# A change to a kernel

A Trainium2 kernel in Tile for eight cores. Each change is traced through the code before it is run; then its result is given, and at the end why.

## The inputs

From the reference program:

~~~python
D_MODEL = 1024
BATCH = 1
SEQ = 256
DEPTH = 1
DEC_BATCH = 1
DEC_SEQ = 256
PAST_LEN = 128
GRID_W = 64
NA_HEADS = 8
NA_HEAD_DIM = 64
NA_WIDTH = NA_HEADS * NA_HEAD_DIM
NA_ROWS = 8
NA_COLS = 16
NA_KEY_COLS = 2 * NA_COLS
SG_WIDTH = 512
SG_GROUPS = 4
SG_GROUP_DIM = SG_WIDTH // SG_GROUPS
SG_CHUNK = 128
CV_WIDTH = 512
CV_KERNEL = 31
IN_WIDTH = 3 * NA_WIDTH + 2 * SG_WIDTH + 2 * CV_WIDTH
SPLIT_POINTS = (NA_WIDTH, 2 * NA_WIDTH, 3 * NA_WIDTH, 3 * NA_WIDTH + SG_WIDTH,
                3 * NA_WIDTH + 2 * SG_WIDTH, 3 * NA_WIDTH + 2 * SG_WIDTH + CV_WIDTH)
N_BRANCH = 3
N_EXPERTS = 16
N_GROUPS = 4
EXPERTS_PER_GROUP = N_EXPERTS // N_GROUPS
TOP_K = 2
EXPERT_FF = 512
ALPHA = (2 * DEPTH) ** 0.25
BETA = (8 * DEPTH) ** -0.25
LN_EPS = 1e-5
NEG_INF = -1e30
kernel_name = "hybrid_na_sgmlp_conv_moe_encoder"
~~~

The reference program's inputs, by name, type and shape, before any split over the cores:

~~~text
x_prompt: bfloat16 [1, 256, 1024]
x_sample: bfloat16 [1, 256, 1024]
emb_ln_g: bfloat16 [1024]
emb_ln_b: bfloat16 [1024]
w_in: bfloat16 [1, 1024, 3584]
b_in: bfloat16 [1, 3584]
w_gate: bfloat16 [1, 1024, 3072]
b_gate: bfloat16 [1, 3072]
rpb: bfloat16 [1, 8, 15, 31]
w_a_o: bfloat16 [1, 512, 1024]
sg_ln_g: bfloat16 [1, 512]
sg_ln_b: bfloat16 [1, 512]
w_s: bfloat16 [1, 4, 128, 128]
b_s: bfloat16 [1, 4, 128]
w_b_o: bfloat16 [1, 512, 1024]
conv_w: bfloat16 [1, 31, 512]
conv_b: bfloat16 [1, 512]
cv_ln_g: bfloat16 [1, 512]
cv_ln_b: bfloat16 [1, 512]
w_c_o: bfloat16 [1, 512, 1024]
w_o: bfloat16 [1, 1024, 1024]
b_o: bfloat16 [1, 1024]
ln1_g: bfloat16 [1, 1024]
ln1_b: bfloat16 [1, 1024]
w_router: bfloat16 [1024, 16]
b_router: bfloat16 [16]
w_e1: bfloat16 [1, 16, 1024, 512]
w_e3: bfloat16 [1, 16, 1024, 512]
w_e2: bfloat16 [1, 16, 512, 1024]
ln2_g: bfloat16 [1, 1024]
ln2_b: bfloat16 [1, 1024]
~~~

## The kernel

This version passes the check below. Parts that the changes do not touch are left out, as marked.

~~~python
import numpy as np
import ml_dtypes
import concourse.bass as bass
import concourse.tile as tile
from concourse import mybir
from concourse.libnrt import (
    PhysicalAddress,
    get_dma_mask_from_physical,
    logical_to_physical_core_id,
)
from concourse.kernels.custom_comms.operand import DstId, remote_transfer
BF = mybir.dt.bfloat16
F32 = mybir.dt.float32
F16 = mybir.dt.float16
U32 = mybir.dt.uint32
ACT = mybir.ActivationFunctionType
ALU = mybir.AluOpType
AX = mybir.AxisListType
ENG = mybir.EngineType
ALPHA = 2.0 ** 0.25
EPS = 1e-5
NEG = -1e30
# ... lines 23 to 42 left out
def routes(arm, targets, per):
    src = arm.pa.phys
    base = arm.logical - arm.logical % 8
    phys = [
        logical_to_physical_core_id(base + t, arm.node_id_4, trn_type="TRN2")
        for t in targets
    ]
    reach = [get_dma_mask_from_physical(src, p) for p in phys]
    order = sorted(range(len(targets)), key=lambda j: bin(reach[j]).count("1"))
    taken, masks = 0, {}
    for j in order:
        free = reach[j] & ~taken
        mine = [e for e in range(16) if free >> e & 1][:per]
        assert len(mine) == per, (src, phys[j], hex(free))
        masks[j] = mine
        for e in mine:
            taken |= 1 << e
    return [(PhysicalAddress.from_phys(phys[j]), masks[j]) for j in range(len(targets))]
def mask_of(engines):
    return sum(1 << e for e in engines)
def kernel(tc, ins, outs):
    nc = tc.nc
    pe, dve, act, pool, sp = nc.tensor, nc.vector, nc.scalar, nc.gpsimd, nc.sync
    def w(name):
        return ins[name]
# ... lines 68 to 93 left out
    ):
        _n = [0]
        def t(shape, dt=BF, name=None, tag=""):
            _n[0] += 1
            return sb.tile(shape, dt, name=f"{name or 't'}_{_n[0]}", tag=tag)
        def ps(shape, dt=F32, pl=None):
            _n[0] += 1
            return (pl or psA).tile(shape, dt, name=f"ps_{_n[0]}", tag="ps")
        SR = t([128, 8, 8], F32, "SR")
        Fcs = t([128, 4, 512], F16, "Fcs")
        Fa = t([128, 4, 256], F16, "Fa")
        mgr = [t([128, 4, 64], F16, f"mgr{m}") for m in range(2)]
        xat = t([128, 2, 8, 256], F16, "xat")
        xa = [xat[:, n] for n in range(2)]
        fin = t([128, 8, 512], BF, "fin")
        gt = t([64, 8, 3], F32, "gt")
        yrt = t([128, 4096], BF, "yr")
        yr = [
            yrt[:, 8 * a : 8 * a + 8 * n].rearrange("p (r f) -> p r f", r=8)
            for a, n in ((0, 256), (256, 128), (384, 128))
        ]
        big = t([128, 8192], BF, "big")
        cn = t([128, 8, 2], F32, "cn")
        with tc.collective(
            replica_groups=[list(range(8))],
            shared_outs=[SR[:], Fcs[:], Fa[:], mgr[0][:], mgr[1][:], xat[:], gt[:], yrt[:], fin[:], big[:], cn[:]],
            sems=17,
        ) as cc:
            s_t, s_c, s_a, s_m, s_m1, s_x, s_g, s_y0, s_y1, s_f0, s_f1, s_x2, s_y2, s_n, s_z, s_h0, s_h1 = cc.sems
            with tc.manual_schedule():
                CB = t([128, 768], BF, "CB")
                CFb = t([128, 194], BF, "CFb")
                CF = t([128, 194], F32, "CF")
# ... lines 127 to 139 left out
                W = {n: t([128, 8, 128], BF, "W" + n, "W" + n) for n in ("q", "k", "v", "u", "s", "a", "g")}
                Wgt = [t([128, 8, 256], BF, f"Wgt{b}", f"Wgt{b}") for b in range(3)]
                RE = t([16, 128], BF, "RE")
                RA = t([39, 128], BF, "RA")
                RB = t([11, 128], BF, "RB")
                RC = t([16, 128], BF, "RC")
                ROWS = t([14, 512], BF, "ROWS")
# ... lines 147 to 150 left out
                WO = big[:].rearrange("p (k f) -> p k f", k=8)
# ... lines 152 to 156 left out
                def row(name, width=128):
                    a = w(name)
                    a = a[0] if len(a.shape) == 2 else a[:]
                    return a.rearrange("(k p) -> k p", p=width)
                def load_wo(k, n):
                    sp.dma_start(
                        out=WO[:, k : k + n, :],
                        in_=w("w_o")[0, 128 * k : 128 * (k + n), :].rearrange("(k p) f -> p k f", p=128),
                    )
                names = ("emb_ln_g", "emb_ln_b", "b_o", "ln1_g", "ln1_b", "ln2_g", "ln2_b")
                col = {"q": 0, "k": 512, "v": 1024, "u": 1536, "s": 2048, "a": 2560, "g": 3072}
                def load_row(n):
                    j = names.index(n)
                    sp.dma_start(out=ROWS[2 * j : 2 * j + 2, :], in_=row(n, 512))
                def load_x(m):
                    sp.dma_start(out=Wx[m][:], in_=w(f"w_{m}_o")[0].rearrange("(s p) f -> p s f", p=128))
                for arm in tc.SwitchCoreId([ENG.SP], n=128):
                    me = arm.logical % 8
                    i = me % 4
                    xb = w("x_prompt") if me < 4 else w("x_sample")
                    def load_w(n):
                        c0 = col[n] + 128 * i
                        sp.dma_start(
                            out=W[n][:],
                            in_=w("w_in")[0, :, c0 : c0 + 128].rearrange("(k p) f -> p k f", p=128),
                        )
                    def load_t7(h):
                        base = w("rpb")[0, h, 4:11, :]
                        sp.dma_start(
                            out=T7[64 * h : 64 * h + 64, :, :],
                            in_=bass.AP(
                                tensor=base.tensor, offset=base.offset - 48, ap=[[1, 64], [31, 7], [1, 64]]
                            ),
                        )
                    def load_bgate(br):
                        c0 = br * 1024 + 256 * i
                        sp.dma_start(
                            out=RB[2 * br : 2 * br + 2, :],
                            in_=w("b_gate")[0, c0 : c0 + 256].rearrange("(m p) -> m p", p=128),
                        )
                    def load_rb(r_, n):
                        sp.dma_start(out=RB[r_ : r_ + 1, :], in_=w(n)[0] if n == "b_s" else w(n)[:, :])
                    def load_wgt(br):
                        c0 = br * 1024 + 256 * i
                        sp.dma_start(
                            out=Wgt[br][:],
                            in_=w("w_gate")[0, :, c0 : c0 + 256].rearrange("(k p) f -> p k f", p=128),
                        )
                    def load_xo(h):
                        sp.dma_start(
                            out=xo[h * 64 : h * 64 + 64, :],
                            in_=xb[0, 64 * i : 64 * i + 64, h * 512 : h * 512 + 512],
                        )
                    sp.dma_start(out=xin[0][:, 0:512], in_=xb[0, 0:128, 0:512])
                    sp.dma_start(out=xin[0][:, 512:1024], in_=xb[0, 0:128, 512:1024])
                    sp.dma_start(out=xin[1][:], in_=xb[0, 128:256, :])
                    sp.dma_start(out=CB[:], in_=const_bf[:, :])
                    sp.dma_start(out=RE[0:8, :], in_=row("emb_ln_g"))
                    sp.dma_start(out=RE[8:16, :], in_=row("emb_ln_b"))
                    sp.dma_start(out=RA[0:31, :], in_=w("conv_w")[0])
                    load_w("a")
                    sp.dma_start(
                        out=RA[31:38, :],
                        in_=w("b_in")[0, :].rearrange("(s j p) -> j s p", s=7, p=128)[i],
                    )
                    sp.dma_start(out=RA[38:39, :], in_=w("conv_b")[:, :])
                    load_w("g")
                    load_w("s")
                    sp.dma_start(out=wsr[:], in_=w("w_s")[0, 0])
                    load_w("u")
                    load_bgate(0)
                    load_w("q")
                    load_t7(0)
                    load_bgate(1)
                    load_t7(1)
                    load_w("k")
                    load_bgate(2)
                    load_wgt(2)
                    load_rb(6, "cv_ln_g")
                    load_w("v")
                    load_x("c")
                    load_rb(7, "cv_ln_b")
                    load_rb(8, "sg_ln_g")
                    load_xo(0)
                    load_xo(1)
                    sp.dma_start(out=CFb[:], in_=const_f[:, :])
                    load_rb(9, "sg_ln_b")
                    load_rb(10, "b_s")
                    load_row("emb_ln_g")
                    load_row("emb_ln_b")
                def load_e(tiles, name, e, ks=slice(None)):
                    sp.dma_start(
                        out=tiles[e][:, ks], in_=w(name)[0, e].rearrange("(k p) f -> p k f", p=128)[:, ks]
                    )
                def hold(dst, src, eng=pool):
                    eng.tensor_copy(dst, src)
                mhalf = t([128, 4], F32, "mhalf")
                hp = t([128, 286], F16, "hp")
                wz = t([128, 128], BF, "wz")
                dve.memset(wz[:], 0.0)
                pool.memset(mhalf[:], -0.5)
                none8 = t([64, 8], F32, "none8")
                pool.memset(none8[:], -1.0)
                pool.memset(hp[:], 0.0)
                mkb = t([64, 9, 2], BF, "mkb")
                pool.memset(mkb[:], 0.0)
                pool.memset(onf[:], 1.0)
                eps1 = t([128, 1], F32, "eps1")
                pool.memset(eps1[:], EPS)
                epsc = t([128, 2], F32, "epsc")
                pool.memset(epsc[:, 0:1], 0.0)
                pool.memset(epsc[:, 1:2], EPS * 512.0)
                def rstd_of(var_ap, n):
                    ve = t([128, n], F32, "ve")
                    dve.tensor_scalar(ve[:], var_ap, EPS, None, op0=ALU.add)
                    r = t([128, n], F32, "rstd")
                    pool.tensor_tensor(r[:], ve[:], mhalf[:, 0:n], op=ALU.pow)
                    return r
                def pick(lo, n, rows):
                    return ident[0:rows, lo : lo + 1].broadcast_to([rows, n])
                def warm(n, wide=False):
                    pw = ps([128, 512])
                    for _ in range(n):
                        if wide:
                            pe.matmul(pw[:], lhsT=wz[:], rhs=CB[:, 0:512], start=True, stop=True)
                        else:
                            pe.matmul(pw[:, 0:128], lhsT=wz[:], rhs=wz[:], start=True, stop=True)
                def proj(n):
                    o = ps([128, 256])
                    for j, k in enumerate((0, 1, 5, 2, 6, 3, 7, 4)):
                        pe.matmul(o[:], lhsT=W[n][:, k, :], rhs=xT[:, k, :], start=(j == 0), stop=(j == 7))
                    return o
                def send_quad(*sends):
                    for arm in tc.SwitchCoreId([ENG.Pool], n=128):
                        me = arm.logical % 8
                        q0 = me // 4 * 4
                        to = routes(arm, [q0 + j for j in range(4)], 4)
                        for src, dst, sem in sends:
                            cc.remote_dma_fused(
                                [
                                    remote_transfer(
                                        dst_ids=[DstId(rid=pa.rid, pnc=pa.pnc)],
                                        dma_engine_mask=mask_of(en),
                                        remote_sem=sem.sem,
                                        src=src(j),
                                        dst=dst[:, me % 4, :],
                                    )
                                    for j, (pa, en) in enumerate(to)
                                ]
                            )
                def arrived(dst, sem, inc=16):
                    cc.wait_inc(sem, inc, acquire=[dst])
                def pair_sum(pq, part, j, n):
                    pe.matmul(pq[:], lhsT=pairavg, rhs=part, start=(j == 0), stop=(j == n - 1))
                def rstd_pair(pq):
                    m = t([128, 1], F32)
                    dve.tensor_copy(m[:], pq[:, 0:1])
                    ve = t([128, 1], F32)
                    dve.scalar_tensor_tensor(
                        ve[:], m[:], m[:], pq[:, 1:2], op0=ALU.mult, op1=ALU.subtract, reverse1=True
                    )
                    r = t([128, 1], F32)
                    pool.tensor_tensor(r[:], ve[:], mhalf[:, 0:1], op=ALU.pow)
                    return m, r
                def sum_sq(src, dst):
                    junk = t([128, 512], BF, "junk", "xg_")
                    act.activation(junk[:, 0 : src.shape[-1]], src, ACT.Square, accum_out=dst)
                hv = {}
                def spread(n, scale=1.0, pool_=None):
                    j = names.index(n)
                    ph = ps([128, 512], F32, pool_ or psB)
                    for h in range(2):
                        pe.matmul(
                            ph[64 * h : 64 * h + 64, :], lhsT=pick(2 * j + h, 64, 14), rhs=ROWS[:],
                            start=True, stop=True,
                        )
                    hv[n] = t([128, 512], F32, n, f"hv{j % 5}")
                    act.activation(hv[n][:], ph[:], ACT.Copy, scale=scale)
                warm(48)
                ident16 = t([128, 128], F16, "ident16")
# ... lines 337 to 346 left out
                def x_stats(T, h):
                    dve.bn_stats(st0[T][:, h, :], xin[T][:, h * 512 : h * 512 + 512])
                def x_rstd(T):
                    dve.bn_aggr(mv0[T][:], st0[T][:])
                    return rstd_of(mv0[T][:, 1:2], 1)
                def x_norm(T, r):
                    dve.tensor_scalar(
                        xh[T][:], xin[T][:], mv0[T][:, 0:1], r[:], op0=ALU.subtract, op1=ALU.mult
                    )
# ... lines 356 to 358 left out
                def x_transpose(T):
                    ts = slice(T * 128, T * 128 + 128)
                    for k in (4, 5, 6, 7, 0, 1, 2, 3) if T == 0 else (0, 1, 2, 3, 5, 6, 7, 4):
                        if k < 4:
                            dst = tpA[:, k, ts]
                        elif T == 0:
                            dst = tpB[0][:, k - 4, :]
                        else:
                            dst = tpD[:] if k == 4 else tpB[1][:, k - 5, :]
                        pe.transpose(dst, xh[T][:, k * 128 : k * 128 + 128], ident16[:])
                def x_drain_act(T):
                    for k in range(4 + T, 8):
                        act.activation(
                            xT[:, k, T * 128 : T * 128 + 128], tpB[T][:, k - 4 - T, :], ACT.Identity,
                            bias=embb[:, k : k + 1], scale=embg[:, k : k + 1],
                        )
                def x_drain_dve():
                    for k in range(5):
                        dve.tensor_scalar(
                            xT[:, k, :] if k < 4 else xT[:, k, 128:256], tpA[:, k, :] if k < 4 else tpD[:],
                            embg[:, k : k + 1], embb[:, k : k + 1], op0=ALU.mult, op1=ALU.add,
                        )
# ... lines 381 to 390 left out
                PA = t([128, 39], F32, "PA")
# ... lines 392 to 397 left out
                x_drain_dve()
                pool.tensor_copy(idf[:], ident)
                cw = PA[:, 0:31]
                bcf = PA[:, 31:38]
                bq8 = t([128, 1], F32, "bq8")
                bg2 = t([128, 1], F32, "bg2")
                pool.tensor_scalar(bg2[:], bcf[:, 6:7], 0.5, None, op0=ALU.mult)
                pool.tensor_scalar(bq8[:], bcf[:, 0:1], 0.125, None, op0=ALU.mult)
                NP = 21
                dg = yrt[:, 0 : NP * 128].rearrange("p (k c) -> p k c", c=128)
                for k in range(NP):
                    if k % 3 == 2:
                        pool.tensor_scalar(dg[:, k, :], ident, cw[:, k : k + 1], None, op0=ALU.mult)
                    elif k % 4 == 0:
                        act.mul(dg[:, k, :], ident, cw[:, k : k + 1])
                    else:
                        dve.tensor_scalar(dg[:, k, :], ident, cw[:, k : k + 1], None, op0=ALU.mult)
                pool.tensor_tensor(
                    T7[:], T7[:], maskn.unsqueeze(1).broadcast_to([128, 7, 64]), op=ALU.add
                )
                pa_ = proj("a")
                pg_ = proj("g")
                thg = t([128, 256], F32, "thg")
                act.activation(thg[:], pg_[:], ACT.Tanh, bias=bg2[:], scale=0.5)
                ah = t([128, 256], F32, "ah")
                dve.tensor_scalar(ah[:], pa_[:], bcf[:, 5:6], 0.5, op0=ALU.add, op1=ALU.mult)
# ... lines 424 to 437 left out
                gvT = t([128, 256], F16, "gvT")
                act.activation(gvT[:], pvs[:], ACT.Gelu_apprx_tanh, bias=bcf[:, 4:5], scale=1.0)
                gv = t([128, 2, 128], F16, "gv")
                ST = t([128, 4, 2], F32, "ST")
                def own_stats(j, src):
                    st = t([128, 6], F32)
                    dve.bn_stats(st[:], src)
                    return lambda: dve.bn_aggr(ST[:, j, :], st[:])
                pc = [ps([128, 128]) for _ in range(2)]
# ... lines 447 to 459 left out
                ug = t([128, 256], F32, "ug")
                act.activation(ug[:], pu[:], ACT.Gelu_apprx_tanh, bias=bcf[:, 3:4], scale=1.0)
                for T in range(2):
                    for j in range(2):
# ... lines 464 to 486 left out
                )
                cc.wait_inc(s_t, inc, acquire=[SR[:]])
                hold(Wgt[0][0:1, 0, 0:1], ST[0:1, 0, 0:1])
                hold(Wgt[1][0:1, 0, 0:1], ST[0:1, 0, 0:1])
# ... lines 491 to 509 left out
                def gate_part(br, m):
                    pz = ps([128, 256])
                    def part(lo, hi):
                        for k in range(lo, hi):
                            pe.matmul(
                                pz[:], lhsT=Wgt[br][:, k, m * 128 : m * 128 + 128], rhs=xT[:, k, :],
                                start=(k == 0), stop=(k == 7),
                            )
                    j = br * 2 + m
                    def drain():
                        act.activation(tg[:, br, m, :], pz[:], ACT.Tanh, bias=PH[:, j : j + 1], scale=0.5)
                    return part, drain
                def gate_mm(br, m):
                    part, drain = gate_part(br, m)
                    part(0, 8)
                    return drain
# ... lines 526 to 528 left out
                PB = t([128, 11], F32, "PB")
# ... lines 530 to 553 left out
                P_ = {}
                rsum = t([128, 4], F32, "rsum")
                def soft(T, h):
                    s_ = scs[T, h]
                    nm = t([128, 1], F32)
                    dve.tensor_reduce(nm[:], s_[:], axis=AX.X, op=ALU.max, negate=True)
                    Pe = t([128, 256], F16)
                    j = TH.index((T, h))
                    act.activation(
                        Pe[:], s_[:], ACT.Exp, bias=nm[:], scale=1.0, accum_out=rsum[:, j : j + 1]
                    )
                    P_[T, h] = Pe
                TH = [(0, 0), (0, 1), (1, 0), (1, 1)]
                for T in range(2):
                    scores(T)
                PH = t([128, 8], F32, "PH")
# ... lines 570 to 590 left out
                RR = t([128, 128], F32, "RR")
# ... lines 592 to 633 left out
                def normalise(h):
                    dve.reciprocal(rinv[:, 2 * h : 2 * h + 2], rsum[:, 2 * h : 2 * h + 2])
                    for j in (2 * h, 2 * h + 1):
                        Pb[TH[j]] = t([128, 256], F16)
                        dve.tensor_scalar(Pb[TH[j]][:], P_[TH[j]][:], rinv[:, j : j + 1], None, op0=ALU.mult)
# ... lines 639 to 660 left out
                for T in range(2):
# ... lines 662 to 667 left out
                    PT = t([128, 2, 2, 128], F16)
# ... lines 669 to 754 left out
                PC = t([128, 16], F32, "PC")
# ... lines 756 to 787 left out
                pq1 = psB.tile([128, 2], F32, name="pq1", tag="ps")
# ... lines 789 to 807 left out
                pl = psA.tile([64, 16], F32, name="plog", tag="ps")
                def logits(n):
                    for c in ((0,), (1, 2, 3))[n]:
                        for h in range(2):
                            pe.matmul(
                                pl[:], lhsT=y1T[:, c, h * 64 : h * 64 + 64], rhs=wrg[:, h * 4 + c, :],
                                start=(c == 0 and h == 0), stop=(c == 3 and h == 1),
                            )
                def turn(n):
                    ptr = ps([128, 2, 128])
                    for c in range(2):
                        pe.transpose(ptr[:, c, :], y1[:, (2 * n + c) * 128 : (2 * n + c) * 128 + 128], identf)
                    (act.copy if n else dve.tensor_copy)(y1T[:, 2 * n : 2 * n + 2, :], ptr[:])
# ... lines 821 to 835 left out
                def send_x(n):
                    yc = t([128, 256], F16, f"yc{n}")
                    dve.tensor_scalar(
                        yc[:], y1[:, n * 256 : n * 256 + 256], m1, r1[:], op0=ALU.subtract, op1=ALU.mult
                    )
                    sem = (s_x, s_x2)[n]
                    inc = cc.remote_dma_broadcast_einops(xa[n], yc[:], remote_sem=sem, repeat="R p f -> S p R f")
                    return xa[n], sem, inc
# ... lines 844 to 884 left out
                )
                inc = cc.remote_dma_broadcast_einops(gt[:], gate[:], remote_sem=s_g, rearrange="R p S f -> S p R f")
                sent1 = send_x(1)
                arrived(gt[:], s_g, inc)
                arrived(*sent0)
                arrived(*sent1)
                hold(E3w[0][0:1, 4, 0:1], gate[0:1, 0, 0:1])
                load_e(E3w, "w_e3", 0, slice(4, 8))
                hold(E1w[1][0:1, 0, 0:1], gate[0:1, 0, 0:1])
                load_e(E1w, "w_e1", 1)
                hold(E3w[1][0:1, 0, 0:1], gate[0:1, 0, 0:1])
                load_e(E3w, "w_e3", 1)
                for e in range(2):
                    hold(E2w[e][0:1, 0, 0:1], gate[0:1, 0, 0:1])
                    load_e(E2w, "w_e2", e)
                dve.tensor_scalar(mkb[:, 0:8], gt[:, :, 0:2], 0.0, None, op0=ALU.is_gt)
                pp = ps([128, 9, 2], F32, psB)
                pe.matmul(pp[:], lhsT=trid[0:64, :], rhs=mkb[:], start=True, stop=False)
# ... lines 903 to 911 left out
                for R in range(8):
                    for e in range(2):
                        eng = pool if e and R in (3, 5, 7) else dve
                        eng.tensor_scalar(
                            Pm[:, R, e, :], iota1, qs[:, R, e : e + 1], None, op0=ALU.is_equal
                        )
# ... lines 918 to 920 left out
                gtb = t([64, 8, 2], F16, "gtb")
                pool.tensor_tensor(rden[:], gt[:, :, 2], none8[:], op=ALU.pow)
                pool.tensor_tensor(
                    gtb[:], gt[:, :, 0:2], rden[:].unsqueeze(2).broadcast_to([64, 8, 2]), op=ALU.mult
                )
                dgt = t([64, 2, 8, 64], F16, "dgt")
                for e in range(2):
                    pool.tensor_tensor(
                        dgt[:, e],
                        ident16[0:64, 0:64].unsqueeze(1).broadcast_to([64, 8, 64]),
# ... lines 931 to 935 left out
                xg = t([128, 8, 256], F16, "xg", "Wgt2")
                for cs in ((0, 1), (2,), (3,)):
                    pgs = {(c, h): ps([128, 256]) for c in cs for h in range(2)}
                    for R in range(8):
                        for c in cs:
                            for h in range(2):
                                hs = slice(h * 64, h * 64 + 64)
                                lo = c % 2 * 128
                                pe.matmul(
                                    pgs[c, h][:], lhsT=xa[c // 2][hs, R, lo : lo + 128],
                                    rhs=Pm[hs, R].rearrange("p e s -> p (e s)"),
                                    start=(R == 0), stop=(R == 7),
                                )
                    for c in cs:
                        dve.tensor_scalar(
                            xg[:, c, :], pgs[c, 0][:], PC[:, c : c + 1], PC[:, 8 + c : 9 + c],
# ... lines 952 to 954 left out
                        act.activation(
                            xg[:, d, :], pgs[c, 1][:], ACT.Identity, bias=PC[:, 8 + d : 9 + d], scale=PC[:, d : d + 1]
                        )
                PTm = t([128, 2, 512], F16, "PTm", "Wg")
                def transpose_slots(e):
                    ptp = ps([128, 512], F32, psB)
                    for R in range(8):
                        pe.matmul(
                            ptp[:, R * 64 : R * 64 + 64], lhsT=Pm[0:64, R, e, :], rhs=dgt[:, e, R, :],
                            start=True, stop=True,
                        )
                    dve.tensor_scalar(PTm[:, e, :], ptp[:], 0.5, None, op0=ALU.mult)
# ... lines 967 to 978 left out
                dve.tensor_copy(cti[:], cadj[:])
                inc = cc.remote_dma_broadcast_einops(cn[:], cadj[:], remote_sem=s_n, repeat="R p f -> S p R f")
                cc.wait_inc(s_n, inc, acquire=[cn[:]])
                Yt = t([128, 2, 2, 512], BF, "Yt", "Wgt1")
                hTs = []
                for e in range(2):
# ... lines 985 to 987 left out
                    def hidden(wt, pt_, m, js):
                        for j in js:
                            pe.matmul(
                                pt_[:, m, :], lhsT=wt[:, ks[j], m * 128 : m * 128 + 128],
                                rhs=xg[:, ks[j], e * 128 : e * 128 + 128], start=(j == 0), stop=(j == 7),
                            )
# ... lines 994 to 1001 left out
                    th = t([128, 4, 128], F32, "th", f"xin{e}")
                    act.activation(th[:], p1[:], ACT.Tanh, scale=0.5)
                    sl = t([128, 4, 128], F32, "sl", f"xh{e}")
                    dve.scalar_tensor_tensor(sl[:], th[:], 1.0, p1[:], op0=ALU.add, op1=ALU.mult)
# ... lines 1006 to 1008 left out
                    if e == 0:
                        z1 = t([128, 512], F32, "z1", "Wk")
                        dve.scalar_tensor_tensor(z1[:], y1[:], m1, hv["ln1_g"][:], op0=ALU.subtract, op1=ALU.mult)
                        x1 = t([128, 512], F32, "x1", "Wu")
                        dve.scalar_tensor_tensor(x1[:], z1[:], r1[:], hv["ln1_b"][:], op0=ALU.mult, op1=ALU.add)
                dum2 = t([128, 1], F32, "dum2")
                act.activation(dum2[:], onf[:, 0:1], ACT.Sqrt)
                pieces = ((0, 256), (256, 128), (384, 128))
                def second(n, e):
                    lo, wd = pieces[n]
                    pY = ps([128, 2, wd])
                    for m in range(4):
                        pe.matmul(
                            pY[:], lhsT=hTs[e][:, m, :],
                            rhs=E2w[e][:, m, :].rearrange("p (h f) -> p h f", h=2)[:, :, lo : lo + wd],
                            start=(m == 0), stop=(m == 3),
                        )
                    if e == 0:
                        dve.tensor_copy(Yt[:, e, :, lo : lo + wd], pY[:])
                    else:
                        act.copy(Yt[:, e, :, lo : lo + wd], pY[:])
                def combine(n):
                    lo, wd = pieces[n]
                    yp = t([128, 8, wd], BF, f"yp{n}", ("Wgt0", "Wxc", "Wxb")[n])
                    q = 512 // wd
                    for j, S in enumerate(range(0, 8, q)):
                        pm = ps([128, q, wd])
                        for s in range(q):
                            for e in range(2):
                                for h in range(2):
                                    pe.matmul(
                                        pm[64 * h : 64 * h + 64, s, :],
                                        lhsT=PTm[:, e, (S + s) * 64 : (S + s) * 64 + 64],
                                        rhs=Yt[:, e, h, lo : lo + wd], start=(e == 0), stop=(e == 1),
                                    )
                        if j % 2 == 0:
                            dve.tensor_copy(yp[:, S : S + q, :], pm[:])
                        else:
                            act.copy(yp[:, S : S + q, :], pm[:])
                    sem = (s_y0, s_y1, s_y2)[n]
                    inc = cc.remote_dma_broadcast_einops(
                        yr[n], yp[:], remote_sem=sem, rearrange="R p S f -> S p R f"
                    )
                    return yr[n], sem, inc
                y2 = t([128, 512], F32, "y2", "Ws")
                sts = t([128, 2, 3], F32, "sts")
                pq2 = psB.tile([128, 1], F32, name="pq2", tag="ps")
                def collect(n):
                    lo, wd = pieces[n]
                    cs = slice(lo, lo + wd)
                    py2 = ps([128, wd])
                    for R in range(8):
                        pe.matmul(py2[:], lhsT=ident, rhs=yr[n][:, R, :], start=(R == 0), stop=(R == 7))
                    dve.scalar_tensor_tensor(
                        y2[:, cs], py2[:], 1.0, x1[:, cs], op0=ALU.mult, op1=ALU.add, accum_out=sts[:, 0, n : n + 1]
                    )
                    sum_sq(y2[:, cs], sts[:, 1, n : n + 1])
                def slots_to_rows(Pj, e):
                    ptp = ps([128, 512], F32, psB)
                    for R in range(8):
                        pe.matmul(
                            ptp[:, R * 64 : R * 64 + 64], lhsT=Pj[0:64, R, :], rhs=dgt[:, e, R, :],
                            start=True, stop=True,
                        )
                    return ptp
                def chunk(e, a, b, drain):
                    qj = t([128, 8], F32, "qj")
                    dve.tensor_scalar(qj[:], qs[:, :, e], a, b, op0=ALU.mult, op1=ALU.add)
                    Pj = t([128, 8, 128], F16, "Pj", "xT")
                    for R in range(8):
                        dve.tensor_scalar(Pj[:, R, :], iota1, qj[:, R : R + 1], None, op0=ALU.is_equal)
                    pg = [ps([128, 512]) for _ in range(2)]
                    for R in range(8):
                        for h in range(2):
                            hs = slice(h * 64, h * 64 + 64)
                            pe.matmul(
                                pg[h][:], lhsT=Pj[hs, R, :], rhs=xat[hs, :, R, :], start=(R == 0), stop=(R == 7)
                            )
                    ptp = slots_to_rows(Pj, e)
                    xs = t([128, 2, 512], F16, "xs", "Wxc")
                    dve.tensor_copy(xs[:, 0], pg[0][:])
                    act.copy(xs[:, 1], pg[1][:])
                    xj = t([128, 8, 128], F16, "xj", "Wgt2")
                    for h in range(2):
# ... lines 1093 to 1095 left out
                        for c in range(4):
# ... lines 1097 to 1102 left out
                            else:
                                act.activation(
                                    xj[:, d, :], pt[:, c, :], ACT.Identity, bias=PC[:, 8 + d : 9 + d],
                                    scale=PC[:, d : d + 1],
                                )
                    drain(ptp)
# ... lines 1109 to 1112 left out
                    th = t([128, 512], F32, "th", "xin0")
                    act.activation(th[:], p1[:], ACT.Tanh, scale=0.5)
                    sl = t([128, 512], F32, "sl", "xh0")
                    dve.scalar_tensor_tensor(sl[:], th[:], 1.0, p1[:], op0=ALU.add, op1=ALU.mult)
                    hs_ = t([128, 512], BF, "hs", "hT0")
                    dve.tensor_tensor(hs_[:], sl[:], p3[:], op=ALU.mult)
                    pth = ps([128, 4, 128], BF)
# ... lines 1120 to 1124 left out
                def spill(e):
# ... lines 1126 to 1129 left out
                    def add_rows(ptp):
                        dve.scalar_tensor_tensor(PTm[:, d, :], ptp[:], 0.5, PTm[:, d, :], op0=ALU.mult, op1=ALU.add)
                    hj = chunk(e, -1.0, 257.0, add_rows)
                    Yj = t([128, 2, 512], F32, "Yj", "Wgt0")
                    for h in range(2):
                        pY = ps([128, 512])
                        for m in range(4):
                            pe.matmul(
                                pY[:], lhsT=hj[:, m, :], rhs=E2w[e][:, m, h * 512 : h * 512 + 512],
                                start=(m == 0), stop=(m == 3),
                            )
                        act.activation(Yj[:, h, :], pY[:], ACT.Copy, scale=mk[:, 0:1])
                        dve.scalar_tensor_tensor(
                            Yt[:, d, h, :], Yt[:, d, h, :], mk[:, 1:2], Yj[:, h, :], op0=ALU.mult, op1=ALU.add
                        )
                    act.activation(mk[:, 0:1], mk[:, 0:1], ACT.Sqrt)
                for n, e in ((0, 0), (0, 1), (1, 0), (2, 0), (1, 1), (2, 1)):
                    second(n, e)
                spr = nc.values_load(
                    spi[0:1, 0:1], engines=[ENG.PE, ENG.DVE, ENG.Activation], min_val=-128, max_val=128
                )
                with tc.If(spr != 0):
                    with tc.If(spr > 0):
                        spill(0)
                    with tc.If(spr < 0):
                        spill(1)
                sent = []
                for n in range(3):
                    sent.append(combine(n))
                    if n == 1:
                        cni = t([128, 1], mybir.dt.int32, "cni")
                        dve.tensor_reduce(cni[:], cn[:].rearrange("p r e -> p (r e)"), axis=AX.X, op=ALU.max)
                for a in sent:
                    arrived(*a)
                warm(8)
                def norm2(y, pq, pm, tz, to):
                    z = t([128, 512], F32, "z2", tz)
                    ob = t([128, 512], BF, "ob", to)
                    m = t([128, 1], F32)
                    dve.tensor_reduce(m[:], pm[:], axis=AX.X, op=ALU.add)
                    m2 = t([128, 1], F32)
                    act.activation(m2[:], m[:], ACT.Square)
                    e = t([128, 1], F32)
                    act.activation(e[:], pq[:], ACT.Identity, bias=eps1[:])
                    sd = t([128, 1], F32)
                    act.activation(sd[:], m2[:], ACT.Sqrt, bias=e[:], scale=-1.0)
                    dve.scalar_tensor_tensor(
                        z[:], y[:], m[:], hv["ln2_g"][:], op0=ALU.subtract, op1=ALU.mult
                    )
                    rs = t([128, 1], F32)
                    dve.reciprocal(rs[:], sd[:])
                    for n in range(2):
                        cs = slice(256 * n, 256 * n + 256)
                        dve.scalar_tensor_tensor(
                            ob[:, cs], z[:, cs], rs[:], hv["ln2_b"][:, cs], op0=ALU.mult, op1=ALU.add
                        )
                    return ob
                for n in range(3):
                    collect(n)
                pm2 = psA.tile([128, 3], F32, name="pm2", tag="ps")
                for n in range(2):
                    pair_sum(pq2, sts[:, 1, n : n + 1], n, 3)
                pair_sum(pm2, sts[:, 0, :], 0, 1)
                pair_sum(pq2, sts[:, 1, 2:3], 2, 3)
                ob = norm2(y2, pq2, pm2, "Wa", "ob")
                def send_out(ob, dst, sems):
                    for arm in tc.SwitchCoreId([ENG.Pool], n=128):
                        me = arm.logical % 8
                        if me == 0:
                            for n, sem in enumerate(sems):
                                cc.wait_inc(sem, 56, acquire=[dst[:, :, 256 * n : 256 * n + 256]])
                            continue
                        ((pa, en),) = routes(arm, [0], 8)
                        for n, sem in enumerate(sems):
                            cs = slice(256 * n, 256 * n + 256)
                            cc.remote_dma_fused(
                                [
                                    remote_transfer(
                                        dst_ids=[DstId(rid=pa.rid, pnc=pa.pnc)],
                                        dma_engine_mask=mask_of(en),
                                        remote_sem=sem.sem,
                                        src=ob[:, cs],
                                        dst=dst[:, me, cs],
                                    )
                                ]
                            )
                def store_out(ob, src, eng, kind):
                    for arm in tc.SwitchCoreId([kind], n=128):
                        if arm.logical % 8 == 0:
                            for h in range(2):
                                eng.dma_start(
                                    out=outs[0][0, 0:64, h * 512 : h * 512 + 512], in_=ob[h * 64 : h * 64 + 64, :]
                                )
                            for n in range(2):
                                for h in range(2):
                                    for b in range(2):
                                        r0 = 1 - b
                                        c0 = h * 512 + n * 256
                                        eng.dma_start(
                                            out=outs[b][0, 64 * r0 : 256, c0 : c0 + 256].rearrange(
                                                "(r p) f -> p r f", p=64
                                            ),
                                            in_=src[h * 64 : h * 64 + 64, 4 * b + r0 : 4 * b + 4, n * 256 : n * 256 + 256],
                                        )
                send_out(ob, fin, (s_f0, s_f1))
                store_out(ob, fin, sp, ENG.SP)
                most = nc.values_load(
                    cni[0:1, 0:1], engines=[ENG.PE, ENG.DVE, ENG.Activation, ENG.Pool], min_val=0, max_val=512
                )
                ypx = yrt[:].rearrange("p (r f) -> p r f", r=8)
                yx = big[:, 0:4096].rearrange("p (r f) -> p r f", r=8)
                fin2 = big[:, 4096:8192].rearrange("p (r f) -> p r f", r=8)
                def more(e, j):
                    PTj = t([128, 512], F16, "PTj", "Wg")
                    hj = chunk(
                        e, 1.0, -128.0 * j, lambda ptp: dve.tensor_scalar(PTj[:], ptp[:], 0.5, None, op0=ALU.mult)
                    )
                    Yj = t([128, 2, 512], BF, "Yj", "Wgt1")
                    for h in range(2):
                        pY = ps([128, 512])
                        for m in range(4):
                            pe.matmul(
                                pY[:], lhsT=hj[:, m, :], rhs=E2w[e][:, m, h * 512 : h * 512 + 512],
                                start=(m == 0), stop=(m == 3),
                            )
                        dve.tensor_copy(Yj[:, h, :], pY[:])
                    for S in range(8):
                        pm = ps([128, 512])
                        for h in range(2):
                            pe.matmul(
                                pm[64 * h : 64 * h + 64, :], lhsT=PTj[:, S * 64 : S * 64 + 64], rhs=Yj[:, h, :],
                                start=True, stop=True,
                            )
                        dve.tensor_tensor(ypx[:, S, :], pm[:], ypx[:, S, :], op=ALU.add)
                with tc.If(most > 128):
                    dve.memset(yrt[:], 0.0)
                    for e in range(2):
                        ct = nc.values_load(
                            cti[0:1, e : e + 1], engines=[ENG.PE, ENG.DVE, ENG.Activation], min_val=0, max_val=512
                        )
                        with tc.If(ct > 128):
                            more(e, 1)
                            with tc.If(ct > 256):
                                more(e, 2)
                                with tc.If(ct > 384):
                                    more(e, 3)
                    inc = cc.remote_dma_broadcast_einops(yx, ypx, remote_sem=s_z, rearrange="R p S f -> S p R f")
                    cc.wait_inc(s_z, inc, acquire=[yx])
                    px = ps([128, 512])
                    for R in range(8):
                        pe.matmul(px[:], lhsT=ident, rhs=yx[:, R, :], start=(R == 0), stop=(R == 7))
                    y2x = t([128, 512], F32, "y2x", "Wu")
                    stx = t([128, 2], F32, "stx")
                    dve.scalar_tensor_tensor(
                        y2x[:], px[:], 1.0, y2[:], op0=ALU.mult, op1=ALU.add, accum_out=stx[:, 0:1]
                    )
                    sum_sq(y2x[:], stx[:, 1:2])
                    pmx = ps([128, 1], F32, psB)
                    pair_sum(pmx, stx[:, 0:1], 0, 1)
                    pqx = ps([128, 1], F32, psB)
                    pair_sum(pqx, stx[:, 1:2], 0, 1)
                    obx = norm2(y2x, pqx, pmx, "Wk", "Wv")
                    send_out(obx, fin2, (s_h0, s_h1))
                    store_out(obx, fin2, pool, ENG.Pool)
~~~

## The check

Each version is built for the chip and then run in the instruction-level simulator with its race detector on. The run must end, and the outputs must be finite and agree with the reference within bounds. A version can fail by a data race, a semaphore race, a deadlock, NaN or inf, wrong values, a read of memory that it has not written, or a refusal by the build. The simulator fills memory that was never written with NaN and refuses most reads of bytes that still belong to an earlier tile. Tile gives a tile its slot at its first write; tiles of one tag take their slots in the order in which the code first writes them, while other ready work may be reordered; a deadlock over slots is found when the kernel is built.

## Change 1, to the kernel above

~~~diff
--- before.py
+++ after.py
@@ -261,8 +261,6 @@
                 mkb = t([64, 9, 2], BF, "mkb")
                 pool.memset(mkb[:], 0.0)
                 pool.memset(onf[:], 1.0)
-                eps1 = t([128, 1], F32, "eps1")
-                pool.memset(eps1[:], EPS)
                 epsc = t([128, 2], F32, "epsc")
                 pool.memset(epsc[:, 0:1], 0.0)
                 pool.memset(epsc[:, 1:2], EPS * 512.0)
@@ -1168,48 +1166,43 @@
                     m = t([128, 1], F32)
                     dve.tensor_reduce(m[:], pm[:], axis=AX.X, op=ALU.add)
                     m2 = t([128, 1], F32)
-                    act.activation(m2[:], m[:], ACT.Square)
-                    e = t([128, 1], F32)
-                    act.activation(e[:], pq[:], ACT.Identity, bias=eps1[:])
+                    pool.tensor_scalar(m2[:], m[:], m[:], -1.0, op0=ALU.mult, op1=ALU.mult)
                     sd = t([128, 1], F32)
-                    act.activation(sd[:], m2[:], ACT.Sqrt, bias=e[:], scale=-1.0)
+                    act.activation(sd[:], pq[:], ACT.Sqrt, bias=m2[:])
                     dve.scalar_tensor_tensor(
                         z[:], y[:], m[:], hv["ln2_g"][:], op0=ALU.subtract, op1=ALU.mult
                     )
                     rs = t([128, 1], F32)
                     dve.reciprocal(rs[:], sd[:])
-                    for n in range(2):
-                        cs = slice(256 * n, 256 * n + 256)
-                        dve.scalar_tensor_tensor(
-                            ob[:, cs], z[:, cs], rs[:], hv["ln2_b"][:, cs], op0=ALU.mult, op1=ALU.add
-                        )
+                    dve.scalar_tensor_tensor(ob[:], z[:], rs[:], hv["ln2_b"][:], op0=ALU.mult, op1=ALU.add)
                     return ob
+                pair_sum(pq2, epsc[:, 1:2], 0, 4)
                 for n in range(3):
                     collect(n)
                 pm2 = psA.tile([128, 3], F32, name="pm2", tag="ps")
-                for n in range(2):
-                    pair_sum(pq2, sts[:, 1, n : n + 1], n, 3)
+                pair_sum(pq2, sts[:, 1, 0:1], 1, 4)
                 pair_sum(pm2, sts[:, 0, :], 0, 1)
-                pair_sum(pq2, sts[:, 1, 2:3], 2, 3)
+                for n in range(1, 3):
+                    pair_sum(pq2, sts[:, 1, n : n + 1], n + 1, 4)
                 ob = norm2(y2, pq2, pm2, "Wa", "ob")
                 def send_out(ob, dst, sems):
                     for arm in tc.SwitchCoreId([ENG.Pool], n=128):
                         me = arm.logical % 8
                         if me == 0:
-                            for n, sem in enumerate(sems):
-                                cc.wait_inc(sem, 56, acquire=[dst[:, :, 256 * n : 256 * n + 256]])
+                            for h, sem in enumerate(sems):
+                                cc.wait_inc(sem, 56, acquire=[dst[64 * h : 64 * h + 64]])
                             continue
                         ((pa, en),) = routes(arm, [0], 8)
-                        for n, sem in enumerate(sems):
-                            cs = slice(256 * n, 256 * n + 256)
+                        for h, sem in enumerate(sems):
+                            hs = slice(64 * h, 64 * h + 64)
                             cc.remote_dma_fused(
                                 [
                                     remote_transfer(
                                         dst_ids=[DstId(rid=pa.rid, pnc=pa.pnc)],
                                         dma_engine_mask=mask_of(en),
                                         remote_sem=sem.sem,
-                                        src=ob[:, cs],
-                                        dst=dst[:, me, cs],
+                                        src=ob[hs, :],
+                                        dst=dst[hs, me, :],
                                     )
                                 ]
                             )
@@ -1220,18 +1213,20 @@
                                 eng.dma_start(
                                     out=outs[0][0, 0:64, h * 512 : h * 512 + 512], in_=ob[h * 64 : h * 64 + 64, :]
                                 )
-                            for n in range(2):
-                                for h in range(2):
-                                    for b in range(2):
-                                        r0 = 1 - b
-                                        c0 = h * 512 + n * 256
-                                        eng.dma_start(
-                                            out=outs[b][0, 64 * r0 : 256, c0 : c0 + 256].rearrange(
-                                                "(r p) f -> p r f", p=64
-                                            ),
-                                            in_=src[h * 64 : h * 64 + 64, 4 * b + r0 : 4 * b + 4, n * 256 : n * 256 + 256],
-                                        )
+                            for h in range(2):
+                                for b in range(2):
+                                    r0 = 1 - b
+                                    eng.dma_start(
+                                        out=outs[b][0, 64 * r0 : 256, h * 512 : h * 512 + 512].rearrange(
+                                            "(r p) f -> p r f", p=64
+                                        ),
+                                        in_=src[h * 64 : h * 64 + 64, 4 * b + r0 : 4 * b + 4, :],
+                                    )
                 send_out(ob, fin, (s_f0, s_f1))
+                for d in (SR, Fcs, Fa, *mgr, cn, gt):
+                    sp.keepalive_nop([sp.lower_ap(d[0:1, 0, :])])
+                for d in (*xa, *yr):
+                    sp.keepalive_nop([sp.lower_ap(d[0:1, 0, :])])
                 store_out(ob, fin, sp, ENG.SP)
                 most = nc.values_load(
                     cni[0:1, 0:1], engines=[ENG.PE, ENG.DVE, ENG.Activation, ENG.Pool], min_val=0, max_val=512
@@ -1287,7 +1282,8 @@
                     pmx = ps([128, 1], F32, psB)
                     pair_sum(pmx, stx[:, 0:1], 0, 1)
                     pqx = ps([128, 1], F32, psB)
-                    pair_sum(pqx, stx[:, 1:2], 0, 1)
+                    pair_sum(pqx, epsc[:, 1:2], 0, 2)
+                    pair_sum(pqx, stx[:, 1:2], 1, 2)
                     obx = norm2(y2x, pqx, pmx, "Wk", "Wv")
                     send_out(obx, fin2, (s_h0, s_h1))
                     store_out(obx, fin2, pool, ENG.Pool)
~~~

### Trace

**1. Hunks, in order.**
- Setup: `eps1` and its memset are removed; `epsc` stays.
- `norm2`: `m2` becomes a Pool `tensor_scalar`; `e` goes; `sd` reads `pq` directly; `ob` is written by one DVE instruction.
- Sums: `epsc[:, 1:2]` enters the `pq2` group (psB, tag "ps") before the `collect` calls; the group counts to 4; `pm2` is unchanged.
- `send_out`: split by partition half instead of by columns, still on s_f0/s_f1 and s_h0/s_h1, wait 56.
- `store_out`: loops h, b with 512-column rows.
- New `sp.keepalive_nop` calls over SR, Fcs, Fa, mgr, cn, gt, xa, yr.
- Rare path: `pqx` gains the epsilon term.

**2. Who still reads `eps1`?** Among printed lines only `act.activation(e[:], pq[:], ACT.Identity, bias=eps1[:])`, which is deleted. Left-out lines could name it; they cannot be checked. `epsc` is written at setup: column 0 by 0.0, column 1 by `EPS * 512.0`. The new reads use column 1, so written bytes are read, after a Pool memset that Tile orders before the PE read.

**3. Does the epsilon come out with the right size?** `pairavg` itself is left out. In the passing code `m` is the mean over 1024 columns: `sts[:, 0, n]` holds sums over one partition's pieces (256+128+128 = 512 columns), and `pair_sum` followed by the reduce over three columns must give that mean. So the matmul weighs each partition of a pair by 1/1024. The epsilon term then gives 2 × 512 × EPS / 1024 = EPS. Hence `pq` = E[y²] + EPS, the value that `e` held before.

**4. Signs in `norm2`.** `pool.tensor_scalar(m2[:], m[:], m[:], -1.0, op0=ALU.mult, op1=ALU.mult)` gives m·m·(-1) = -m². ACTIVATE computes func(scale·in + bias), as the Trainium skill states under "ScalarE: Activation LUTs"; with scale 1 that is sqrt(E + EPS - m²). The old form was sqrt(-m² + e), the same quantity. `m` and `m2` are fp32 SBUF [128,1], so Pool touches no PSUM. `m` comes from DVE and Tile puts the semaphore between them. `pq` is PSUM read by ScalarE at a 4-byte address, which is legal; the bias is an SBUF column.

The single `ob` instruction covers 512 columns: `z`, `hv["ln2_b"]` and `ob` are all [128,512]. Its union equals the two former halves.

**5. PSUM group of `pq2`, run by hand.**
- j=0, n=4: start True, stop False (epsc).
- j=1: False, False (sts column 0).
- the `pm2` group: start and stop True, a psA tile.
- n=1 gives j=2: False, False. n=2 gives j=3: stop True.

Can another `start` clear the bits of this open group? The Trainium skill's PSUM page says a first matmul clears a whole 2 KiB bank on the quadrants it writes. PSUM tiles are padded to a bank, and `collect` writes psA tiles (`py2 = ps([128, wd])`), as does `pm2`. No psB write is printed between j=0 and j=3, and a live `pq2` would keep its bank anyway. All four terms land; `act` reads only after j=3.

**6. Could the earlier first write of `pq2` block on a slot?** It moves from after the three `collect` calls to before them. The psB tiles written earlier in `spread`, `transpose_slots` and `slots_to_rows` in spill have their printed readers earlier in the code; none waits for `pq2`. `collect` takes no psB slot. The order of first writes in that tag is unchanged. No cycle forms. spill and chunk are partly left out, but both lie before this point.

**7. Rare path.** `pqx` runs j=0 of 2 with epsc, j=1 of 2 with `stx[:, 1:2]`: one start, one stop. `pmx` has a separate bank. Without this hunk the epsilon would be missing; with it `norm2` receives the same form in both calls.

**8. `send_out` counts.** Seven senders with `routes(arm, [0], 8)` use eight engines each. The passing code waited for 56 = 7 × 8 per semaphore, one increment per engine and transfer. Now each semaphore again gets one transfer per sender: s_f0 for partitions 0–63, s_f1 for 64–127. Would 64 partitions leave engines idle? 64/8 = 8 rows each, and 64 also divides evenly. How the builder splits a fused transfer is not printed; the printed mask still names eight engines. Shapes: `ob[hs, :]` is [64,512]; `dst[hs, me, :]` is [64,512]. For h=1 both begin at partition 64, so partitions correspond.

The acquire `dst[64*h : 64*h+64]` covers all eight rows of the half, so the two waits together cover `fin`. `fin2` is a [128,8,512] view of `big`, so the same slices fit.

**9. `store_out` indices.**
- b=0: r0=1, output rows 64:256 give (3, 64); source rows 1:4. Shape [64,3,512] on both sides.
- b=1: r0=0, rows 0:256 give (4, 64); source 4:8. Shape [64,4,512].
- h=1: columns 512:1024, source partitions 64:128.

Core 0's own rows 0:64 come from `ob`. The missing `src[:, 0]` is never read. Four DMAs cover what eight 256-column ones did. Each read of half h follows the acquire of that half on Pool, and Tile orders SP behind it.

**10. The keepalive instructions.** Slices: `SR[0:1,0,:]` is [1,8], Fcs [1,512], Fa [1,256], mgr [1,64], cn [1,2], gt [1,3]; xa entries are [128,8,256] views and yr [128,8,wd] views, so `d[0:1, 0, :]` is valid for each. Could SP wait for something that waits for SP? The printed arrivals of SR, cn, gt, xa and yr come earlier, on Pool; `cn` through `cc.wait_inc(s_n, ...)`, yr through `arrived(*a)`. None waits for the stores. Those for Fcs, Fa and mgr are left out. Do later writes conflict? `dve.memset(yrt[:], 0.0)` in the rare path comes after the nops in code, and Tile orders the write behind an earlier access. Whether `keepalive_nop` and `lower_ap` accept these symbolic tiles is not shown by any printed line. That stays the open risk.

**11. Weighing.** Arithmetic, flags, shapes and semaphore totals all agree, and no fault was found. The riskiest new access is core 0's read of `fin` by partition halves, closed by `cc.wait_inc(sem, 56, acquire=[dst[64 * h : 64 * h + 64]])`. What remains is an unprinted use of `eps1` or a refusal of the new nops, neither of which is indicated by the code. The forecast is a pass.

Verdict before the run: it passes the check (chance of passing: 82 in 100).

### Result

The version passed the check.

## Why change 1 passed

A near version deadlocked:

~~~text
concourse.bass_interp.DeadlockException: Deadlock detected!
Tile ps_288_6476 (needed by I-6442, BassTileConditionalBlock from kernel.py::1150) is waiting for a slot of tag 'ps' of pool 'psB' (bufs=2); only 1 of that tag's slots is held (by pq2_6392), but this control-flow block can't start until as many are free as its body uses.
If the tiles on a line above must be live at the same time, raise bufs= for their tag or give some of them another tag.
Core 0, ins I-6669, InstMatmult from kernel.py::1037 deadlocked waiting for instruction I-6658, InstTensorScalarPtr from kernel.py::1141 to complete in instruction I-6669
[cut]
~~~

From that version to this one (the hunks that bear on the fault; 3 others are left out):

~~~diff
--- before.py
+++ after.py
@@ -1052,5 +1052,4 @@
                 sts = t([128, 2, 3], F32, "sts")
                 pq2 = psB.tile([128, 1], F32, name="pq2", tag="ps")
-                pair_sum(pq2, epsc[:, 1:2], 0, 4)
                 def collect(n):
                     lo, wd = pieces[n]
@@ -1176,10 +1175,7 @@
                     rs = t([128, 1], F32)
                     dve.reciprocal(rs[:], sd[:])
-                    for n in range(2):
-                        cs = slice(256 * n, 256 * n + 256)
-                        dve.scalar_tensor_tensor(
-                            ob[:, cs], z[:, cs], rs[:], hv["ln2_b"][:, cs], op0=ALU.mult, op1=ALU.add
-                        )
+                    dve.scalar_tensor_tensor(ob[:], z[:], rs[:], hv["ln2_b"][:], op0=ALU.mult, op1=ALU.add)
                     return ob
+                pair_sum(pq2, epsc[:, 1:2], 0, 4)
                 for n in range(3):
                     collect(n)
~~~

The riskiest spot is the first write of `pq2`, because it takes one of the two slots of tag `ps` in `psB` (the message's `bufs=2`). In the near version `pair_sum(pq2, epsc[:, 1:2], 0, 4)` stood right after the `pq2` tile call, before `with tc.If(spr != 0):`. The message says the conditional block cannot start until as many slots are free as its body uses; `pq2_6392` held one and left one free, fewer than the body uses, so the block with `ps_288_6476` could not start. The slot could not be freed either. The last reader of `pq2` is the `sd` activation in `norm2`, which needs `collect`, which needs `combine`, which needs the `Yt` and `PTm` that `spill` updates. The message's I-6669, an InstMatmult, waits for I-6658 in that chain.

The passing version writes the same term just before `for n in range(3):` / `collect(n)`, after the block and the `combine` calls. Until then `pq2` has no slot, since Tile gives one at the first write. `collect` and `pm2` use psA only, so nothing between first write and last read asks psB for more. The later block, `with tc.If(most > 128):`, comes after the read in `norm2`, so its psB tiles find `pq2` released. The rule comes from the message and from Tile's slot rule.

On a chip. No chip run of this version is shown, and a pass in the simulator leaves that open.

The trace in hindsight. The forecast was right. Step 6 decided it by testing the first write's place, but it did not state that a conditional block needs all its body's slots at its start; step 11 ranked `fin` as the riskiest access instead.

False in step 6: "both lie before this point"; `chunk` also runs later through `more`, after the last read of `pq2`.

False in steps 9 and 10: "the acquire of that half on Pool" and "come earlier, on Pool"; `cc.wait_inc` executes nothing by default, and the later reads of the acquired buffers wait themselves.

The pass settles that no left-out line needs `eps1` and that the keepalive nops build. Steps 2, 3 and 10 rested partly on left-out lines.

To carry over. When an accumulation's first matmul is moved earlier, check whether a `tc.If` block that uses the same pool tag lies between that first write and the tile's last read, and whether enough slots remain free for the block's body.
